# Rescheduled mixer hooks, next-layer squares moved into the gating stage, per-tile input semaphores, transpose-based factor spreading

A Trainium2 kernel in raw Bass, reviewed for correctness before it was run.

## The reference

~~~python
import math
import jax, jax.numpy as jnp
from jax import lax
import numpy as np
D_MODEL = 1024
BATCH = 1
SEQ = 512
DEPTH = 2
D_PLE = 256
D_MIX = D_MODEL
ATTN_WIDTH = D_MIX // 2
N_DIFF_HEADS = 4
DIFF_V_DIM = ATTN_WIDTH // N_DIFF_HEADS
DIFF_QK_DIM = DIFF_V_DIM // 2
CONV_WIDTH = D_MIX - ATTN_WIDTH
N_CONV_GROUPS = 8
CONV_GROUP_DIM = CONV_WIDTH // N_CONV_GROUPS
CONV_K = 3
D_IN = 3 * ATTN_WIDTH + 3 * CONV_WIDTH
D_FF = 2816
Q_BLOCK = 128
EPS = 1e-6
kernel_name = "hymba_diffattn_shortconv_macaron_ple"
def rmsnorm(x, g):
    xf = x.astype(jnp.float32)
    y = xf * lax.rsqrt(jnp.mean(xf * xf, axis=-1, keepdims=True) + EPS)
    return (y * g.astype(jnp.float32)).astype(x.dtype)
def swiglu(x, w_gate, w_up, w_down):
    return (jax.nn.silu(x @ w_gate) * (x @ w_up)) @ w_down
def causal_diff_attention(q, k, v, lam):
    b, s, h, dv = v.shape
    n_blocks = s // Q_BLOCK
    scale = 1.0 / math.sqrt(DIFF_QK_DIM)
    k_pos = jnp.arange(s)
    def block(i):
        start = i * Q_BLOCK
        qb = lax.dynamic_slice_in_dim(q, start, Q_BLOCK, axis=1)
        sc = jnp.einsum('bqhmd,bkhmd->bhmqk', qb, k).astype(jnp.float32) * scale
        q_pos = start + jnp.arange(Q_BLOCK)
        mask = k_pos[None, :] <= q_pos[:, None]
        sc = jnp.where(mask, sc, -jnp.inf)
        a = jax.nn.softmax(sc, axis=-1)
        diff = a[:, :, 0] - lam * a[:, :, 1]
        return jnp.einsum('bhqk,bkhe->bqhe', diff.astype(v.dtype), v)
    out = lax.map(block, jnp.arange(n_blocks))
    return jnp.transpose(out, (1, 0, 2, 3, 4)).reshape(b, s, h, dv)
def causal_dwconv(u, w, bias):
    c = u.shape[-1]
    y = lax.conv_general_dilated(
        u, w[:, None, :].astype(u.dtype), window_strides=(1,),
        padding=[(CONV_K - 1, 0)], dimension_numbers=('NWC', 'WIO', 'NWC'),
        feature_group_count=c)
    return y + bias
def setup_inputs(seed: int = 0) -> dict:
    key = jax.random.key(seed)
    ks = iter(jax.random.split(key, 32))
    def nrm(shape, scale):
        return jax.random.normal(next(ks), shape, jnp.float32) * scale
    def gain(shape):
        return 1.0 + nrm(shape, 0.01)
    return {
        "x": nrm((BATCH, SEQ, D_MODEL), 1.0),
        "p": nrm((DEPTH, BATCH, SEQ, D_PLE), 1.0),
        "ffn1_norm": gain((DEPTH, D_MODEL)),
        "ffn1_w_gate": nrm((DEPTH, D_MODEL, D_FF), D_MODEL ** -0.5),
        "ffn1_w_up": nrm((DEPTH, D_MODEL, D_FF), D_MODEL ** -0.5),
        "ffn1_w_down": nrm((DEPTH, D_FF, D_MODEL), D_FF ** -0.5),
        "mix_norm": gain((DEPTH, D_MODEL)),
        "w_in": nrm((DEPTH, D_MODEL, D_IN), D_MODEL ** -0.5),
        "q_norm": gain((DEPTH, DIFF_QK_DIM)),
        "k_norm": gain((DEPTH, DIFF_QK_DIM)),
        "lambda_q1": nrm((DEPTH, DIFF_QK_DIM), 0.1),
        "lambda_k1": nrm((DEPTH, DIFF_QK_DIM), 0.1),
        "lambda_q2": nrm((DEPTH, DIFF_QK_DIM), 0.1),
        "lambda_k2": nrm((DEPTH, DIFF_QK_DIM), 0.1),
        "attn_out_norm": gain((DEPTH, DIFF_V_DIM)),
        "conv_w": nrm((DEPTH, CONV_K, CONV_WIDTH), CONV_K ** -0.5),
        "conv_b": nrm((DEPTH, CONV_WIDTH), 0.01),
        "conv_out_norm": gain((DEPTH, CONV_WIDTH)),
        "w_out": nrm((DEPTH, D_MIX, D_MODEL), D_MIX ** -0.5),
        "ffn2_norm": gain((DEPTH, D_MODEL)),
        "ffn2_w_gate": nrm((DEPTH, D_MODEL, D_FF), D_MODEL ** -0.5),
        "ffn2_w_up": nrm((DEPTH, D_MODEL, D_FF), D_MODEL ** -0.5),
        "ffn2_w_down": nrm((DEPTH, D_FF, D_MODEL), D_FF ** -0.5),
        "ple_norm": gain((DEPTH, D_MODEL)),
        "ple_w_gate": nrm((DEPTH, D_MODEL, D_MODEL), D_MODEL ** -0.5),
        "ple_w_proj": nrm((DEPTH, D_PLE, D_MODEL), D_PLE ** -0.5),
    }
def reference(x, p, ffn1_norm, ffn1_w_gate, ffn1_w_up, ffn1_w_down,
              mix_norm, w_in, q_norm, k_norm,
              lambda_q1, lambda_k1, lambda_q2, lambda_k2, attn_out_norm,
              conv_w, conv_b, conv_out_norm, w_out,
              ffn2_norm, ffn2_w_gate, ffn2_w_up, ffn2_w_down,
              ple_norm, ple_w_gate, ple_w_proj):
    b, s, _ = x.shape
    splits = [ATTN_WIDTH, 2 * ATTN_WIDTH, 3 * ATTN_WIDTH,
              3 * ATTN_WIDTH + CONV_WIDTH, 3 * ATTN_WIDTH + 2 * CONV_WIDTH]
    for i in range(DEPTH):
        lam_init = 0.8 - 0.6 * math.exp(-0.3 * i)
        x = x + 0.5 * swiglu(rmsnorm(x, ffn1_norm[i]), ffn1_w_gate[i], ffn1_w_up[i], ffn1_w_down[i])
        h = rmsnorm(x, mix_norm[i])
        z = h @ w_in[i]
        q, k, v, g_b, g_c, hc = jnp.split(z, splits, axis=-1)
        q = rmsnorm(q.reshape(b, s, N_DIFF_HEADS, 2, DIFF_QK_DIM), q_norm[i])
        k = rmsnorm(k.reshape(b, s, N_DIFF_HEADS, 2, DIFF_QK_DIM), k_norm[i])
        v = v.reshape(b, s, N_DIFF_HEADS, DIFF_V_DIM)
        lam = (jnp.exp(jnp.sum(lambda_q1[i].astype(jnp.float32) * lambda_k1[i].astype(jnp.float32)))
               - jnp.exp(jnp.sum(lambda_q2[i].astype(jnp.float32) * lambda_k2[i].astype(jnp.float32)))
               + lam_init)
        o = causal_diff_attention(q, k, v, lam)
        o = (rmsnorm(o, attn_out_norm[i]) * (1.0 - lam_init)).reshape(b, s, ATTN_WIDTH)
        yc = g_b * causal_dwconv(g_c * hc, conv_w[i], conv_b[i])
        yc = rmsnorm(yc.reshape(b, s, N_CONV_GROUPS, CONV_GROUP_DIM),
                     conv_out_norm[i].reshape(N_CONV_GROUPS, CONV_GROUP_DIM)).reshape(b, s, CONV_WIDTH)
        x = x + jnp.concatenate([o, yc], axis=-1) @ w_out[i]
        x = x + 0.5 * swiglu(rmsnorm(x, ffn2_norm[i]), ffn2_w_gate[i], ffn2_w_up[i], ffn2_w_down[i])
        gate = jax.nn.sigmoid(rmsnorm(x, ple_norm[i]) @ ple_w_gate[i])
        x = x + gate * (p[i] @ ple_w_proj[i])
    return x
_drawn_inputs = setup_inputs
def setup_inputs(seed=0):
    import zlib
    import numpy as np
    out = dict(_drawn_inputs(seed))
    spreads = {}
    factors = {'ffn1_norm': 7.353,
     'mix_norm': 3.337,
     'q_norm': 8.0,
     'k_norm': 8.0,
     'lambda_k1': 3.253,
     'attn_out_norm': 64.0,
     'conv_b': 57.368,
     'conv_out_norm': 62.807,
     'ffn2_norm': 8.0,
     'ple_norm': 64.0}
    for name, (base, spread) in spreads.items():
        noise = np.random.default_rng([zlib.crc32(name.encode()), seed]).standard_normal(out[name].shape)
        drawn = base * np.exp(spread * noise) if base else spread * noise
        out[name] = __import__('jax').numpy.asarray(drawn.astype(out[name].dtype))
    for name, factor in factors.items():
        out[name] = (out[name] * factor).astype(out[name].dtype)
    return out
~~~

## The kernel before

This version passed the check below.

Parts that the change does not touch are left out, as marked.

~~~python
from contextlib import ExitStack
import math
import numpy as np
import concourse.bass as bass
from concourse import mybir
P = 128
T = 512
D = 1024
KD = D // P
D_FF = 2816
LAYERS = 2
D_PLE = 256
KP = D_PLE // P
HEADS = 4
QK = 64
EPS = 1e-6
PARTS = (12, 10)
assert sum(PARTS) * P == D_FF
PLE_BLOCKS = KD + KP
MIX = ([(k, 0) for k in "qkv"] + [(k, 1) for k in "qkv"] + [(k, 0) for k in "chb"]
       + [(k, 2) for k in "qkv"] + [(k, 1) for k in "chb"] + [(k, 3) for k in "qkv"]
       + [(k, 2) for k in "chb"] + [(k, 3) for k in "chb"])
COLUMN = {"q": 0, "k": 4, "v": 8, "b": 12, "c": 16, "h": 20}
FFN_CHUNKS = sum(2 * f + KD for f in PARTS)
AT_FFN = (0, FFN_CHUNKS + len(MIX) + KD)
AT_MIX = FFN_CHUNKS
AT_OUT = AT_MIX + len(MIX)
AT_PLE = AT_FFN[1] + FFN_CHUNKS
CHUNKS = AT_PLE + KD
RAW = 4
BLOCKS = max(PARTS)
G_FFN1, G_MIX, G_FFN2, G_PLE = (KD * s for s in range(4))
G_Q = 4 * KD
G_K = G_Q + 1
G_O = G_K + 1
G_CB = G_O + 1
G_CN = G_CB + 4
G_CW = G_CN + 4
GAINS = G_CW + 12
RESID = 4
NORMS = RESID + 4 * HEADS
def lambda_init(layer):
    return 0.8 - 0.6 * math.exp(-0.3 * layer)
def mix_hooks():
    places = []
    def put(chunk, block, task, head):
        places.append((chunk, block, len(places), task, head))
    for h in range(HEADS):
        b = MIX.index(("q", h))
        late = h == 0
        put(b + 1 + late, 3 - 3 * late, "q_sum", h)
        put(b + 2, 1 + 3 * late, "q_spread", h)
        put(b + 2, 2 + 3 * late, "k_sum", h)
        put(b + 2 + late, 7 * (1 - late), "k_spread", h)
        put(b + 3, 5, "v_turn", h)
        for i, (c, k) in enumerate([(3, 3), (3, 7), (4, 4), (5, 1)]):
            put(b + c, k, "score", (h, i))
        for i, (c, k) in enumerate([(4, 2), (4, 7), (5, 4), (5, 6)]):
            put(b + c, k, "turn", (h, i))
        put(b + 6, 1, "attend", h)
        put(b + 6, 6, "o_sum", h)
        put(b + 7, 2, "o_spread", h)
        c = MIX.index(("c", h))
        put(c + 3, 3, "c_sum", h)
        put(c + 3, 6, "c_spread", h)
    hooks = {}
    for chunk, block, _, task, head in sorted(places):
        hooks.setdefault(chunk, []).append((block, task, head))
    return hooks
HOOKS = mix_hooks()
_ORDER = [(t[0], h) for c in sorted(HOOKS) for _, t, h in HOOKS[c] if t.endswith("_sum")]
_SPREADS = [(t[0], h) for c in sorted(HOOKS) for _, t, h in HOOKS[c] if t.endswith("_spread")]
assert _ORDER == _SPREADS and len(_ORDER) == 4 * HEADS
NORM_AT = {name: 2 + i for i, name in enumerate(_ORDER)}
RESID_AT = (0, 1, NORMS - 2, NORMS - 1)
Y_AT = {name: i for i, name in enumerate(n for n in _ORDER if n[0] in "oc")}
CONV_STEPS = 4
def build(nc, w_gu, w_down, w_mix, w_out, w_ple, x_in, p_in, vec_in, lam_in, out):
    f32, f32r = mybir.dt.float32, mybir.dt.float32r
    ALU, ACT, AX = mybir.AluOpType, mybir.ActivationFunctionType, mybir.AxisListType
    ctx = ExitStack()
    with ctx:
        def sb(name, cols, dt=f32):
            return ctx.enter_context(nc.sbuf_tensor(name, [P, cols], dt))
        def bank(name, banks=1):
            return ctx.enter_context(nc.psum_tensor(name, [P, banks * T], f32))
        def sem(name):
            return ctx.enter_context(nc.semaphore(name))
# ... lines 89 to 95 left out
        rstd = sb("rstd", T)
        square_sum = sb("square_sum", T)
        square = sb("square", T)
        square_x = square
        std, inv = sb("std", 8), sb("inv", 8)
        inv_wide = sb("inv_wide", T)
        tmp_a, tmp_b, tmp_c, tmp_d = (sb(f"tmp_{c}", T) for c in "abcd")
        q_t = [sb(f"q_t{s}", T) for s in range(2)]
# ... lines 104 to 112 left out
        row_top, row_max, row_sum, row_inv = (sb(f"row_{s}", 2) for s in ("top", "max", "sum", "inv"))
        ident, causal = sb("ident", P), sb("causal", P)
        ones2, halves = sb("ones2", 2), sb("halves", 2)
        eps = sb("eps", 1)
        vecs, gain = sb("vecs", LAYERS * GAINS), sb("gain", GAINS)
# ... lines 118 to 120 left out
        neg_lam, neg_lam_now = sb("neg_lam", LAYERS), sb("neg_lam_now", 1)
        p_raw = exps
        acc = [bank(f"acc{s}") for s in range(2)]
        scores = bank("scores", 2)
        turned = bank("turned")
        values = bank("values")
        sums = bank("sums")
        spread = bank("spread")
        raw_loaded = [sem(f"raw_loaded{s}") for s in range(RAW)]
        x_loaded, consts_loaded, p_loaded, out_stored = (
            sem(s) for s in ("x_loaded", "consts_loaded", "p_loaded", "out_stored"))
        zeroed, consts_ready, setup_step, lam_exp_ready, gain_scaled, gain_ready = (
            sem(s) for s in ("zeroed", "consts_ready", "setup_step", "lam_exp_ready", "gain_scaled", "gain_ready"))
        hi_split = sem("hi_split")
        lo_split = sem("lo_split")
        group_done = sem("group_done")
        drained = sem("drained")
        x_done = sem("x_done")
        h_hi_done, h_lo_done = sem("h_hi_done"), sem("h_lo_done")
        sq_x_done, sq_x_added = sem("sq_x_done"), sem("sq_x_added")
        square_done, sums_done, std_done, inv_done, wide_done, spread_done, norm_used = (
            sem(s) for s in ("square_done", "sums_done", "std_done", "inv_done", "wide_done", "spread_done", "norm_used"))
        silu_done, inner_done, a_hi_done, a_lo_done = (
            sem(s) for s in ("silu_done", "inner_done", "a_hi_done", "a_lo_done"))
        v_turned, v_rows_ready = sem("v_turned"), sem("v_rows_ready")
        scores_done, masked, max_done, max_ready, exp_done, inv_step, diff_step, diff_ready = (
            sem(s) for s in ("scores_done", "masked", "max_done", "max_ready", "exp_done", "inv_step", "diff_step", "diff_ready"))
        turn_done, diff_t_ready, attended, o_ready = (
            sem(s) for s in ("turn_done", "diff_t_ready", "attended", "o_ready"))
        conv_step, conv_done = sem("conv_step"), sem("conv_done")
        y_hi_done, y_lo_done = sem("y_hi_done"), sem("y_lo_done")
        p_hi_done, p_lo_done = sem("p_hi_done"), sem("p_lo_done")
        sigmoid_done, gated = sem("sigmoid_done"), sem("gated")
        def tile(t, k, n=1):
            return t[:, k * T:(k + n) * T]
        def dyn(t, k):
            return t[:, bass.ds(k * T, T)]
        def inner(l, f, part, t):
            return (2 * l + f) * sum(PARTS) + sum(PARTS[:part]) + t
        def ahead(turn, j):
            return (turn, j + 2) if j < 2 else (turn + 1, j - 2)
        block = ctx.enter_context(nc.Block())
        @block.sync
        def _(sp):
            def load(slot, src):
                sp.dma_start(raw[slot][:, 0:src.shape[-1]], src).then_inc(raw_loaded[slot], 16)
            def load_section(l, at, count, source):
                with sp.Fori(0, count // RAW) as i:
                    for j in range(RAW):
                        sp.wait_ge(lo_split, l * CHUNKS + at + RAW * i + j - RAW + 1)
                        load(j, source(RAW * i + j))
            sp.dma_start(vecs[:, :], vec_in).then_inc(consts_loaded, 16)
            sp.dma_start(lam_vecs[:, :], lam_in.partition_broadcast(P)).then_inc(consts_loaded, 16)
            for k in range(KD):
                sp.dma_start(tile(x, k), x_in[:, k * T:(k + 1) * T]).then_inc(x_loaded, 16)
            sp.sem_inc(p_loaded, 16)
            for semaphore in raw_loaded:
                sp.sem_inc(semaphore, 16 * CHUNKS // RAW)
            with sp.Fori(1, LAYERS + 1) as l:
                sp.wait_ge(p_lo_done, l)
                sp.wait_ge(diff_ready, l * 4 * HEADS)
                sp.dma_start(p_raw[:, :], p_in[l - 1, :, :]).then_inc(p_loaded, 16)
                for f in range(2):
                    at, done = AT_FFN[f], 0
                    for part, tiles in enumerate(PARTS):
                        load_section(l, at, 2 * tiles, lambda n: w_gu[l - 1, f, 2 * done + n, :, :])
                        at += 2 * tiles
                        load_section(l, at, KD, lambda n: w_down[part][l - 1, f, n, :, :])
                        at += KD
                        done += tiles
                    if f == 0:
                        load_section(l, AT_MIX, len(MIX), lambda n: w_mix[l - 1, n, :, :])
                        load_section(l, AT_OUT, KD, lambda n: w_out[l - 1, n, :, :])
                load_section(l, AT_PLE, KD, lambda n: w_ple[l - 1, n, :, :])
            for k in range(KD):
                sp.wait_ge(x_done, LAYERS * KD + k + 1)
                sp.dma_start(out[:, k * T:(k + 1) * T], tile(x, k)).then_inc(out_stored, 16)
            sp.wait_ge(out_stored, 16 * KD)
        @block.gpsimd
        def _(pool):
            pool.memset(ident[:, :], 0.0).then_inc(zeroed, 1)
            pool.memset(causal[:, :], 0.0).then_inc(zeroed, 1)
            pool.memset(ones2[:, :], 1.0).then_inc(consts_ready, 1)
            pool.memset(halves[:, :], 0.0).then_inc(zeroed, 1)
            pool.memset(eps[:, :], EPS).then_inc(consts_ready, 1)
# ... lines 206 to 216 left out
        CONSTS = 7
        @block.tensor
        def _(pe):
            def passes(to, k, slot, right_hi, right_lo, start, stop):
                hi, lo = w_hi[slot][:, k * P:(k + 1) * P], w_lo[slot][:, k * P:(k + 1) * P]
                pe.matmul(to, hi, right_lo, start=start, stop=False)
                pe.matmul(to, hi, right_hi, start=False, stop=False)
                return pe.matmul(to, lo, right_hi, start=False, stop=stop)
            def group(l, turn, j, right, blocks, tile_ready=None, hooks=()):
                n = l * CHUNKS + 4 * turn + j
# ... lines 227 to 229 left out
                for k in range(blocks):
                    if tile_ready:
                        tile_ready(k)
                    ins = passes(acc[j % 2][:, :], k, j % 2, tile(right[0], k), tile(right[1], k),
                                 k == 0, k == blocks - 1)
                    if k == blocks - 1:
                        ins.then_inc(group_done, 1)
                    while hooks and hooks[0][0] <= k:
                        hooks.pop(0)[1]()
            def column_sums(nu, of, which, ready, count):
                pe.wait_ge(ready, count)
                pe.wait_ge(std_done, nu)
                for j in range(4):
                    ins = pe.matmul(sums[:, 2 * j:2 * j + 2], of[:, j * P:(j + 1) * P], which[:, :],
                                    start=True, stop=True)
                ins.then_inc(sums_done, 1)
            def spread_factors(nu):
                pe.wait_ge(wide_done, nu + 1)
                pe.wait_ge(norm_used, nu)
                for j in range(4):
                    ins = pe.matmul(spread[:, j * P:(j + 1) * P], inv_wide[:, j * P:(j + 1) * P], ident[:, :],
                                    start=True, stop=True)
                ins.then_inc(spread_done, 1)
            def resid_hooks(l, s):
                nu = l * NORMS + RESID_AT[s]
                return ([(KD - 1, lambda: column_sums(nu, square_sum, ones2, sq_x_added, (l * RESID + s + 1) * (KD - 1)))],
                        [(3, lambda: spread_factors(nu))])
            def h_ready(l, s):
                return lambda k: pe.wait_ge(h_lo_done, (l * RESID + s) * KD + k + 1)
            def section(l, turn, turns, right, blocks, ready=None, hooks=((), ())):
                if ready:
                    for j in range(4):
                        group(l, turn, j, right, blocks, tile_ready=ready if j == 0 else None,
                              hooks=hooks[j] if j < 2 else ())
                with pe.Fori(1 if ready else 0, turns) as i:
                    for j in range(4):
                        group(l, turn + i, j, right, blocks)
            def ffn(l, f):
                turn = AT_FFN[f] // 4
                for part, tiles in enumerate(PARTS):
                    if part == 0:
                        section(l, turn, tiles // 2, (h_hi, h_lo), KD, ready=h_ready(l, 2 * f),
# ... lines 272 to 275 left out
                    section(l, turn, KD // 4, (a_hi, a_lo), tiles,
                            ready=lambda k: pe.wait_ge(a_lo_done, inner(l, f, part, k) + 1))
                    turn += KD // 4
            def mix_task(l, task, head):
# ... lines 280 to 283 left out
                if task.endswith("_sum"):
                    at = NORM_AT[task[0], h]
                    column_sums(l * NORMS + at, square, ones2 if task == "o_sum" else halves,
                                square_done, l * 4 * HEADS + at - 2 + 1)
                elif task.endswith("_spread"):
                    spread_factors(l * NORMS + NORM_AT[task[0], h])
                elif task == "v_turn":
                    pe.wait_ge(drained, l * CHUNKS + AT_MIX + MIX.index(("v", h)) + 1)
                    pe.wait_ge(o_ready, c)
                    for j in range(4):
                        ins = pe.transpose(values[:, j * P:(j + 1) * P], v_t[:, j * P:(j + 1) * P], ident[:, :])
                    ins.then_inc(v_turned, 1)
                elif task == "score":
                    pe.wait_ge(norm_used, l * NORMS + NORM_AT["k", h] + 1)
                    pe.wait_ge(exp_done, e)
                    n = P * (i + 1)
                    for m in range(2):
                        rows = slice(QK * m, QK * (m + 1))
                        ins = pe.matmul(scores[:, m * T:m * T + n], q_t[s][rows, i * P:(i + 1) * P],
                                        k_t[s][rows, 0:n], start=True, stop=True)
                    ins.then_inc(scores_done, 1)
                elif task == "turn":
                    pe.wait_ge(diff_ready, e + 1)
                    pe.wait_ge(diff_t_ready, e)
                    for j in range(i + 1):
                        at = diff_at[i] + j * P
                        ins = pe.transpose(turned[:, j * P:(j + 1) * P], diff[:, at:at + P], ident[:, :])
                    ins.then_inc(turn_done, 1)
                elif task == "attend":
                    pe.wait_ge(v_rows_ready, c + 1)
                    pe.wait_ge(diff_t_ready, 4 * c + 4)
                    for j in range(4):
                        ins = pe.matmul(values[:, j * P:T], v_rows[s][:, j * P:(j + 1) * P],
                                        diff_t[:, j * T + j * P:(j + 1) * T], start=j == 0, stop=j == 3)
                    ins.then_inc(attended, 1)
            def mixer_hooks(l, c):
                return [(k, lambda task=task, head=head: mix_task(l, task, head)) for k, task, head in HOOKS.get(c, [])]
# ... lines 321 to 331 left out
            def embed(l):
                def both(turn, j, **how):
# ... lines 334 to 339 left out
                    for k in range(KP):
                        passes(scores[:, (j % 2) * T:(j % 2 + 1) * T], KD + k, j % 2, tile(p_hi, k), tile(p_lo, k),
                               k == 0, k == KP - 1)
                    group(l, turn, j, (h_hi, h_lo), KD, **how)
# ... lines 344 to 365 left out
                embed(l)
        @block.scalar
        def _(act):
            def split(l, turn, j, blocks):
                w = blocks * P
                act.wait_ge(raw_loaded[j], 16 * (l * (CHUNKS // RAW) + turn + 1))
                act.activation(w_hi[j % 2][:, 0:w], raw[j][:, 0:w], ACT.Copy).then_inc(hi_split, 1)
            def result(l, turn, j):
                act.wait_ge(group_done, l * CHUNKS + 4 * turn + j + 1)
            def norm_tile(l, s, k, gain_at):
                if k == 0:
                    act.wait_ge(std_done, l * NORMS + RESID_AT[s])
                elif k > 1:
                    act.wait_ge(sq_x_added, (l * RESID + s) * (KD - 1) + k - 1)
                to = square_sum if k == 0 else square_x
                act.activation(to[:, :], tile(x, k), ACT.Square).then_inc(sq_x_done, 1)
                act.activation(tile(h_hi, k), tile(x, k), ACT.Copy,
                               scale=gain[:, gain_at + k:gain_at + k + 1]).then_inc(h_hi_done, 1)
            def take_std(nu, width):
                act.wait_ge(sums_done, nu + 1)
                act.wait_ge(inv_done, nu)
                act.activation(std[:, :], sums[:, 0:8], ACT.Sqrt, scale=1.0 / width,
                               bias=eps[:, 0:1]).then_inc(std_done, 1)
            def resid_norm(l, s):
                nu = l * NORMS + RESID_AT[s]
                take_std(nu, D)
                act.wait_ge(spread_done, nu + 1)
                act.activation(rstd[:, :], spread[:, :], ACT.Copy).then_inc(norm_used, 1)
            def ffn(l, f):
                turn = AT_FFN[f] // 4
                for part, tiles in enumerate(PARTS):
                    def two_tiles(i, blocks_next=KD, norm=False):
                        for half in range(2):
                            t = inner(l, f, part, 2 * i + half)
                            gate, up = 2 * half, 2 * half + 1
                            result(l, turn + i, gate)
                            split(l, *ahead(turn + i, gate), blocks_next if half else KD)
                            if norm and half == 0:
                                resid_norm(l, 2 * f)
# ... lines 405 to 407 left out
                            result(l, turn + i, up)
                            split(l, *ahead(turn + i, up), blocks_next if half else KD)
                            act.wait_ge(inner_done, t + 1)
                            act.activation(dyn(a_hi, 2 * i + half), tmp_d[:, :], ACT.Copy).then_inc(a_hi_done, 1)
                    if part == 0:
                        two_tiles(0, norm=True)
                    with act.Fori(1 if part == 0 else 0, tiles // 2 - 1) as i:
                        two_tiles(i)
# ... lines 416 to 429 left out
            def mix_task(l, task, head):
# ... lines 431 to 443 left out
                elif task == "score":
# ... lines 445 to 449 left out
                    for m in range(2):
                        ins = act.activation(exps[:, m * T:m * T + n], scores[:, m * T:m * T + n], ACT.Exp,
                                             scale=QK ** -0.5, bias=row_max[:, m:m + 1],
                                             accum_out=row_sum[:, m:m + 1])
                    ins.then_inc(exp_done, 1)
                elif task == "turn":
                    act.wait_ge(turn_done, e + 1)
# ... lines 457 to 467 left out
            def mixer(l):
                for c, (kind, h) in enumerate(MIX):
                    turn, j = (AT_MIX + c) // 4, c % 4
                    result(l, turn, j)
                    split(l, *ahead(turn, j), KD)
                    if c == 0:
                        resid_norm(l, 1)
# ... lines 475 to 482 left out
            def project(l):
                for m in range(KD):
                    turn, j = (AT_OUT + m) // 4, m % 4
                    result(l, turn, j)
                    split(l, *ahead(turn, j), KD)
                    for _, task, head in HOOKS.get(len(MIX) + m + 1, []):
                        mix_task(l, task, head)
                    act.wait_ge(drained, l * CHUNKS + AT_OUT + m + 1)
                    norm_tile(l, 2, m, G_FFN2)
            def embed(l):
                for m in range(KD):
                    turn, j = (AT_PLE + m) // 4, m % 4
                    result(l, turn, j)
                    if m < KD - 2:
                        split(l, *ahead(turn, j), PLE_BLOCKS)
                    if m == 0:
                        resid_norm(l, 3)
                    act.wait_ge(drained, l * CHUNKS + AT_PLE + m + 1)
                    act.wait_ge(gated, l * KD + m)
                    act.activation(tmp_b[:, :], tmp_a[:, :], ACT.Sigmoid).then_inc(sigmoid_done, 1)
            act.wait_ge(setup_step, 2)
            act.activation(lam_exp[:, :], lam_sum[:, :], ACT.Exp).then_inc(lam_exp_ready, 1)
            act.wait_ge(consts_ready, CONSTS)
            act.wait_ge(x_loaded, 16 * KD)
            for semaphore, count in (
                (hi_split, CHUNKS),
                (h_hi_done, RESID * KD),
                (sq_x_done, RESID * KD),
                (square_done, 4 * HEADS),
                (std_done, NORMS),
                (norm_used, RESID),
                (silu_done, 2 * sum(PARTS)),
                (a_hi_done, 2 * sum(PARTS)),
                (v_rows_ready, HEADS),
                (exp_done, 4 * HEADS),
                (diff_t_ready, 4 * HEADS),
                (o_ready, HEADS),
                (y_hi_done, 2 * HEADS),
                (p_hi_done, 1),
                (sigmoid_done, KD),
            ):
                act.sem_inc(semaphore, count)
            with act.Fori(1, LAYERS + 1) as l:
                act.wait_ge(gain_ready, 2 * l + 2)
                act.wait_ge(group_done, l * CHUNKS)
                for j in range(2):
                    split(l, 0, j, KD)
                for k in range(KD):
                    act.wait_ge(x_done, l * KD)
                    norm_tile(l, 0, k, G_FFN1)
                act.wait_ge(p_loaded, 16 * l + 16)
                act.activation(p_hi[:, :], p_raw[:, :], ACT.Copy).then_inc(p_hi_done, 1)
                ffn(l, 0)
                mixer(l)
                project(l)
                ffn(l, 1)
                embed(l)
        @block.vector
        def _(dve):
            def split(l, turn, j, blocks):
                w = blocks * P
                dve.wait_ge(hi_split, l * CHUNKS + 4 * turn + j + 1)
                dve.wait_ge(raw_loaded[j], 16 * (l * (CHUNKS // RAW) + turn + 1))
                dve.tensor_tensor(w_lo[j % 2][:, 0:w], raw[j][:, 0:w],
                                  w_hi[j % 2][:, 0:w].bitcast(f32), ALU.subtract).then_inc(lo_split, 1)
            def result(l, turn, j):
                dve.wait_ge(group_done, l * CHUNKS + 4 * turn + j + 1)
            def scaled(l, turn, j, to):
                dve.tensor_tensor(to, acc[j % 2][:, :], rstd[:, :], ALU.mult).then_inc(drained, 1)
                return l * CHUNKS + 4 * turn + j + 1
            def into_x(l, turn, j, m, factor):
                dve.scalar_tensor_tensor(out=tile(x, m), in0=acc[j % 2][:, :], scalar=factor, in1=tile(x, m),
                                         op0=ALU.mult, op1=ALU.add).then_inc(drained, 1)
            def norm_tile(l, s, k, gain_at):
                t, added = (l * RESID + s) * KD + k, (l * RESID + s) * (KD - 1) + k - 1
                if k:
                    dve.wait_ge(sq_x_done, t + 1)
                    if k > 1:
                        dve.wait_ge(sq_x_added, added)
                    dve.tensor_tensor(square_sum[:, :], square_sum[:, :], square_x[:, :],
                                      ALU.add).then_inc(sq_x_added, 1)
                dve.wait_ge(h_hi_done, t + 1)
                dve.scalar_tensor_tensor(out=tile(h_lo, k), in0=tile(x, k),
                                         scalar=gain[:, gain_at + k:gain_at + k + 1],
                                         in1=tile(h_hi, k).bitcast(f32), op0=ALU.mult,
                                         op1=ALU.subtract).then_inc(h_lo_done, 1)
            def take_inv(nu):
                dve.wait_ge(std_done, nu + 1)
                dve.reciprocal(inv[:, :], std[:, :]).then_inc(inv_done, 1)
                dve.wait_ge(inv_done, nu + 1)
                dve.wait_ge(spread_done, nu)
                dve.tensor_copy(inv_wide[:, :].rearrange("p (c d) -> p c d", d=QK),
                                inv[:, :].unsqueeze(2).broadcast_to([P, 8, QK])).then_inc(wide_done, 1)
            def resid_norm(l, s):
                take_inv(l * NORMS + RESID_AT[s])
                dve.wait_ge(norm_used, l * NORMS + RESID_AT[s] + 1)
            def ffn(l, f):
                turn = AT_FFN[f] // 4
                for part, tiles in enumerate(PARTS):
                    def two_tiles(i, blocks_next=KD, norm=False):
                        for half in range(2):
                            t = inner(l, f, part, 2 * i + half)
                            gate, up = 2 * half, 2 * half + 1
                            result(l, turn + i, gate)
                            split(l, *ahead(turn + i, gate), blocks_next if half else KD)
                            if norm and half == 0:
                                resid_norm(l, 2 * f)
                            dve.wait_ge(silu_done, t)
                            scaled(l, turn + i, gate, tmp_a[:, :])
                            result(l, turn + i, up)
                            split(l, *ahead(turn + i, up), blocks_next if half else KD)
                            count = scaled(l, turn + i, up, tmp_c[:, :])
                            dve.wait_ge(drained, count)
# ... lines 596 to 602 left out
                    if part == 0:
                        two_tiles(0, norm=True)
                    with dve.Fori(1 if part == 0 else 0, tiles // 2 - 1) as i:
                        two_tiles(i)
# ... lines 607 to 617 left out
                    turn += KD // 4
            def link(l, h, step, ins):
                ins.then_inc(conv_step, 1)
                dve.wait_ge(conv_step, (l * HEADS + h) * CONV_STEPS + step + 1)
            def convolve(l, h):
# ... lines 623 to 626 left out
                for t in (1, 0):
                    link(l, h, 3 - t, dve.scalar_tensor_tensor(out=tmp_c[:, :], in0=u_pad[:, t:T + t], scalar=taps[t],
                                                               in1=tmp_c[:, :], op0=ALU.mult, op1=ALU.add))
            def norm_out(l, kind, h, of, gain_at):
                y = l * 2 * HEADS + Y_AT[kind, h]
                k = h + (HEADS if kind == "c" else 0)
                nu = l * NORMS + NORM_AT[kind, h]
                dve.wait_ge(spread_done, nu + 1)
                dve.wait_ge(y_hi_done, y)
                if kind == "o":
# ... lines 637 to 639 left out
                dve.scalar_tensor_tensor(out=tmp_d[:, :], in0=of[:, :], scalar=gain_at, in1=spread[:, :],
                                         op0=ALU.mult, op1=ALU.mult).then_inc(norm_used, 1)
                dve.wait_ge(norm_used, nu + 1)
                dve.wait_ge(y_hi_done, y + 1)
                dve.tensor_tensor(tile(a_lo, k), tmp_d[:, :], tile(a_hi, k).bitcast(f32),
# ... lines 645 to 668 left out
            def mix_task(l, task, head):
# ... lines 670 to 672 left out
                elif task in ("q_spread", "k_spread"):
                    of, g = (q_t[h % 2], G_Q) if task == "q_spread" else (k_t[h % 2], G_K)
                    dve.wait_ge(spread_done, l * NORMS + NORM_AT[task[0], h] + 1)
                    dve.scalar_tensor_tensor(out=of[:, :], in0=of[:, :], scalar=gain[:, g:g + 1],
                                             in1=spread[:, :], op0=ALU.mult, op1=ALU.mult).then_inc(norm_used, 1)
                elif task == "o_spread":
                    norm_out(l, "o", h, o_t, gain[:, G_O:G_O + 1])
# ... lines 680 to 704 left out
            def project(l):
                for m in range(KD):
                    turn, j = (AT_OUT + m) // 4, m % 4
                    result(l, turn, j)
                    split(l, *ahead(turn, j), KD)
                    for _, task, head in HOOKS.get(len(MIX) + m + 1, []):
                        mix_task(l, task, head)
                    into_x(l, turn, j, m, 1.0)
                    dve.wait_ge(drained, l * CHUNKS + AT_OUT + m + 1)
                    norm_tile(l, 2, m, G_FFN2)
            def embed(l):
                for m in range(KD):
                    turn, j = (AT_PLE + m) // 4, m % 4
                    result(l, turn, j)
                    if m < KD - 2:
                        split(l, *ahead(turn, j), PLE_BLOCKS)
                    if m == 0:
                        resid_norm(l, 3)
                    dve.wait_ge(sigmoid_done, l * KD + m)
                    scaled(l, turn, j, tmp_a[:, :])
                    dve.wait_ge(sigmoid_done, l * KD + m + 1)
                    dve.tensor_tensor(tmp_c[:, :], scores[:, (j % 2) * T:(j % 2 + 1) * T], tmp_b[:, :],
                                      ALU.mult).then_inc(gated, 1)
                    dve.wait_ge(gated, l * KD + m + 1)
                    dve.tensor_tensor(tile(x, m), tile(x, m), tmp_c[:, :], ALU.add).then_inc(x_done, 1)
            dve.wait_ge(consts_loaded, 32)
            pairs = lam_vecs[:, :].rearrange("p (m a d) -> p m a d", a=2, d=QK)
            products = lam_prod[:, :].rearrange("p (m d) -> p m d", d=QK)
            dve.tensor_tensor(products, pairs[:, :, 0, :], pairs[:, :, 1, :], ALU.mult).then_inc(setup_step, 1)
            dve.wait_ge(setup_step, 1)
            dve.tensor_reduce(lam_sum[:, :], products, AX.X, ALU.add).then_inc(setup_step, 1)
            dve.wait_ge(lam_exp_ready, 1)
            for l in range(LAYERS):
                lam, g = neg_lam[:, l:l + 1], vecs[:, l * GAINS + G_O:l * GAINS + G_O + 1]
                dve.tensor_tensor(lam, lam_exp[:, 2 * l + 1:2 * l + 2], lam_exp[:, 2 * l:2 * l + 1],
                                  ALU.subtract).then_inc(setup_step, 1)
                dve.wait_ge(setup_step, 3 + 2 * l)
                dve.tensor_scalar(lam, lam, -lambda_init(l), None, ALU.add).then_inc(setup_step, 1)
                dve.tensor_scalar(g, g, 1.0 - lambda_init(l), None, ALU.mult).then_inc(gain_scaled, 1)
            dve.wait_ge(setup_step, 2 + 2 * LAYERS)
            dve.wait_ge(gain_scaled, LAYERS)
            dve.wait_ge(consts_ready, CONSTS)
            dve.wait_ge(x_loaded, 16 * KD)
            for semaphore, count in (
                (lo_split, CHUNKS),
                (drained, CHUNKS),
                (x_done, KD),
                (h_lo_done, RESID * KD),
                (sq_x_added, RESID * (KD - 1)),
                (inv_done, NORMS),
                (wide_done, NORMS),
                (norm_used, NORMS - RESID),
                (inner_done, 2 * sum(PARTS)),
                (a_lo_done, 2 * sum(PARTS)),
# ... lines 759 to 763 left out
                (diff_ready, 4 * HEADS),
                (conv_step, HEADS * CONV_STEPS),
                (conv_done, HEADS),
                (y_lo_done, 2 * HEADS),
                (p_lo_done, 1),
                (gated, KD),
                (gain_ready, 2),
            ):
                dve.sem_inc(semaphore, count)
            with dve.Fori(1, LAYERS + 1) as l:
                dve.wait_ge(h_hi_done, l * RESID * KD)
                dve.tensor_copy(gain[:, :], vecs[:, bass.ds((l - 1) * GAINS, GAINS)]).then_inc(gain_ready, 1)
                dve.tensor_copy(neg_lam_now[:, :], neg_lam[:, bass.ds(l - 1, 1)]).then_inc(gain_ready, 1)
                dve.wait_ge(gain_ready, 2 * l + 2)
                dve.wait_ge(x_done, l * KD)
                dve.wait_ge(group_done, l * CHUNKS)
                for j in range(2):
                    split(l, 0, j, KD)
                for k in range(KD):
                    norm_tile(l, 0, k, G_FFN1)
                dve.wait_ge(p_hi_done, l + 1)
                dve.tensor_tensor(p_lo[:, :], p_raw[:, :], p_hi[:, :].bitcast(f32), ALU.subtract).then_inc(p_lo_done, 1)
                ffn(l, 0)
                mixer(l)
                project(l)
                ffn(l, 1)
                embed(l)
def blocked(w, tiles_in):
    lead = w.shape[:-2]
    w = w.reshape(*lead, tiles_in, P, w.shape[-1] // P, P)
    n = len(lead)
    w = w.transpose(*range(n), n + 2, n + 1, n, n + 3)
    return np.ascontiguousarray(w.reshape(*lead, w.shape[n], P, tiles_in * P))
def columns(v):
    return v.reshape(LAYERS, -1, P).transpose(0, 2, 1)
def kernel(**inputs):
    import concourse.bacc as bacc
# ... lines 801 to 808 left out
    row = 0
    for part, tiles in enumerate(PARTS):
        arrays[f"w_down{part}"] = np.stack(
            [blocked(a[f"{f}_w_down"][:, row:row + tiles * P], tiles) for f in ("ffn1", "ffn2")], axis=1)
# ... lines 813 to 816 left out
    arrays["w_ple"] = np.concatenate([blocked(a["ple_w_gate"], KD), blocked(a["ple_w_proj"], KP)], axis=-1)
    arrays["x_in"] = a["x"].reshape(T, KD, P).transpose(2, 1, 0).reshape(P, KD * T)
    arrays["p_in"] = a["p"].reshape(LAYERS, T, KP, P).transpose(0, 3, 2, 1).reshape(LAYERS, P, KP * T)
    vec = [columns(a[n]) for n in ("ffn1_norm", "mix_norm", "ffn2_norm", "ple_norm")]
    vec += [columns(np.tile(a[n], (1, 2))) for n in ("q_norm", "k_norm")]
# ... lines 822 to 828 left out
    dram = {name: nc.dram_tensor(name, v.shape, mybir.dt.from_np(v.dtype), kind="ExternalInput").ap()
            for name, v in arrays.items()}
    out = nc.dram_tensor("out", (P, KD * T), mybir.dt.float32, kind="ExternalOutput").ap()
# ... lines 832 to 836 left out
~~~

## The change

The change aims to keep the tensor engine from stalling around the RMS norms. The squares for a layer's first norm are now taken during the previous layer's gating stage (or as each input tile lands), so their column sums can run at block 0 of the first FFN chunk. Mixer hooks are spaced to give the scalar and vector engines more time between steps, and in `norm_tile` the high/low split tiles are produced before the squares. The factor spread uses the PE transpose in place of a matmul with the identity.

~~~diff
--- before.py
+++ after.py
@@ -46,21 +46,22 @@
     def put(chunk, block, task, head):
         places.append((chunk, block, len(places), task, head))
     for h in range(HEADS):
         b = MIX.index(("q", h))
-        late = h == 0
-        put(b + 1 + late, 3 - 3 * late, "q_sum", h)
-        put(b + 2, 1 + 3 * late, "q_spread", h)
-        put(b + 2, 2 + 3 * late, "k_sum", h)
-        put(b + 2 + late, 7 * (1 - late), "k_spread", h)
-        put(b + 3, 5, "v_turn", h)
-        for i, (c, k) in enumerate([(3, 3), (3, 7), (4, 4), (5, 1)]):
+        if h == 0:
+            norms = ((2, 1), (2, 5), (2, 6), (3, 2))
+        else:
+            norms = ((1, 5), (2, 3), (2, 4), (3, 1))
+        for (c, k), task in zip(norms, ("q_sum", "q_spread", "k_sum", "k_spread")):
+            put(b + c, k, task, h)
+        for i, (c, k) in enumerate([(3, 4), (4, 1), (4, 6), (5, 3)]):
             put(b + c, k, "score", (h, i))
-        for i, (c, k) in enumerate([(4, 2), (4, 7), (5, 4), (5, 6)]):
+        put(b + 4, 2, "v_turn", h)
+        for i, (c, k) in enumerate([(4, 3), (5, 1), (5, 6), (6, 4)]):
             put(b + c, k, "turn", (h, i))
-        put(b + 6, 1, "attend", h)
-        put(b + 6, 6, "o_sum", h)
-        put(b + 7, 2, "o_spread", h)
+        put(b + 6, 7, "attend", h)
+        put(b + 7, 2, "o_sum", h)
+        put(b + 7, 7, "o_spread", h)
         c = MIX.index(("c", h))
         put(c + 3, 3, "c_sum", h)
         put(c + 3, 6, "c_spread", h)
     hooks = {}
@@ -126,10 +127,10 @@
         values = bank("values")
         sums = bank("sums")
         spread = bank("spread")
         raw_loaded = [sem(f"raw_loaded{s}") for s in range(RAW)]
-        x_loaded, consts_loaded, p_loaded, out_stored = (
-            sem(s) for s in ("x_loaded", "consts_loaded", "p_loaded", "out_stored"))
+        x_loaded = [sem(f"x_loaded{k}") for k in range(KD)]
+        consts_loaded, p_loaded, out_stored = (sem(s) for s in ("consts_loaded", "p_loaded", "out_stored"))
         zeroed, consts_ready, setup_step, lam_exp_ready, gain_scaled, gain_ready = (
             sem(s) for s in ("zeroed", "consts_ready", "setup_step", "lam_exp_ready", "gain_scaled", "gain_ready"))
         hi_split = sem("hi_split")
         lo_split = sem("lo_split")
@@ -171,9 +172,9 @@
                         load(j, source(RAW * i + j))
             sp.dma_start(vecs[:, :], vec_in).then_inc(consts_loaded, 16)
             sp.dma_start(lam_vecs[:, :], lam_in.partition_broadcast(P)).then_inc(consts_loaded, 16)
             for k in range(KD):
-                sp.dma_start(tile(x, k), x_in[:, k * T:(k + 1) * T]).then_inc(x_loaded, 16)
+                sp.dma_start(tile(x, k), x_in[:, k * T:(k + 1) * T]).then_inc(x_loaded[k], 16)
             sp.sem_inc(p_loaded, 16)
             for semaphore in raw_loaded:
                 sp.sem_inc(semaphore, 16 * CHUNKS // RAW)
             with sp.Fori(1, LAYERS + 1) as l:
@@ -246,15 +247,15 @@
             def spread_factors(nu):
                 pe.wait_ge(wide_done, nu + 1)
                 pe.wait_ge(norm_used, nu)
                 for j in range(4):
-                    ins = pe.matmul(spread[:, j * P:(j + 1) * P], inv_wide[:, j * P:(j + 1) * P], ident[:, :],
-                                    start=True, stop=True)
+                    ins = pe.transpose(spread[:, j * P:(j + 1) * P], inv_wide[:, j * P:(j + 1) * P], ident[:, :])
                 ins.then_inc(spread_done, 1)
             def resid_hooks(l, s):
                 nu = l * NORMS + RESID_AT[s]
-                return ([(KD - 1, lambda: column_sums(nu, square_sum, ones2, sq_x_added, (l * RESID + s + 1) * (KD - 1)))],
-                        [(3, lambda: spread_factors(nu))])
+                return ([(KD - 1 if s else 0,
+                          lambda: column_sums(nu, square_sum, ones2, sq_x_added, (l * RESID + s + 1) * (KD - 1)))],
+                        [(5, lambda: spread_factors(nu))])
             def h_ready(l, s):
                 return lambda k: pe.wait_ge(h_lo_done, (l * RESID + s) * KD + k + 1)
             def section(l, turn, turns, right, blocks, ready=None, hooks=((), ())):
                 if ready:
@@ -371,17 +372,21 @@
                 act.wait_ge(raw_loaded[j], 16 * (l * (CHUNKS // RAW) + turn + 1))
                 act.activation(w_hi[j % 2][:, 0:w], raw[j][:, 0:w], ACT.Copy).then_inc(hi_split, 1)
             def result(l, turn, j):
                 act.wait_ge(group_done, l * CHUNKS + 4 * turn + j + 1)
-            def norm_tile(l, s, k, gain_at):
+            def square_tile(l, s, k):
                 if k == 0:
                     act.wait_ge(std_done, l * NORMS + RESID_AT[s])
                 elif k > 1:
                     act.wait_ge(sq_x_added, (l * RESID + s) * (KD - 1) + k - 1)
                 to = square_sum if k == 0 else square_x
                 act.activation(to[:, :], tile(x, k), ACT.Square).then_inc(sq_x_done, 1)
+            def hi_tile(k, gain_at):
                 act.activation(tile(h_hi, k), tile(x, k), ACT.Copy,
                                scale=gain[:, gain_at + k:gain_at + k + 1]).then_inc(h_hi_done, 1)
+            def norm_tile(l, s, k, gain_at):
+                hi_tile(k, gain_at)
+                square_tile(l, s, k)
             def take_std(nu, width):
                 act.wait_ge(sums_done, nu + 1)
                 act.wait_ge(inv_done, nu)
                 act.activation(std[:, :], sums[:, 0:8], ACT.Sqrt, scale=1.0 / width,
@@ -496,15 +501,20 @@
                     if m < KD - 2:
                         split(l, *ahead(turn, j), PLE_BLOCKS)
                     if m == 0:
                         resid_norm(l, 3)
+                    else:
+                        next_square(l, m - 1)
                     act.wait_ge(drained, l * CHUNKS + AT_PLE + m + 1)
                     act.wait_ge(gated, l * KD + m)
                     act.activation(tmp_b[:, :], tmp_a[:, :], ACT.Sigmoid).then_inc(sigmoid_done, 1)
+                next_square(l, KD - 1)
+            def next_square(l, k):
+                act.wait_ge(x_done, l * KD + k + 1)
+                square_tile(l + 1, 0, k)
             act.wait_ge(setup_step, 2)
             act.activation(lam_exp[:, :], lam_sum[:, :], ACT.Exp).then_inc(lam_exp_ready, 1)
             act.wait_ge(consts_ready, CONSTS)
-            act.wait_ge(x_loaded, 16 * KD)
             for semaphore, count in (
                 (hi_split, CHUNKS),
                 (h_hi_done, RESID * KD),
                 (sq_x_done, RESID * KD),
@@ -521,16 +531,19 @@
                 (p_hi_done, 1),
                 (sigmoid_done, KD),
             ):
                 act.sem_inc(semaphore, count)
+            for k in range(KD):
+                act.wait_ge(x_loaded[k], 16)
+                square_tile(1, 0, k)
             with act.Fori(1, LAYERS + 1) as l:
                 act.wait_ge(gain_ready, 2 * l + 2)
                 act.wait_ge(group_done, l * CHUNKS)
-                for j in range(2):
-                    split(l, 0, j, KD)
+                act.wait_ge(x_done, l * KD)
+                split(l, 0, 0, KD)
                 for k in range(KD):
-                    act.wait_ge(x_done, l * KD)
-                    norm_tile(l, 0, k, G_FFN1)
+                    hi_tile(k, G_FFN1)
+                split(l, 0, 1, KD)
                 act.wait_ge(p_loaded, 16 * l + 16)
                 act.activation(p_hi[:, :], p_raw[:, :], ACT.Copy).then_inc(p_hi_done, 1)
                 ffn(l, 0)
                 mixer(l)
@@ -552,21 +565,24 @@
                 return l * CHUNKS + 4 * turn + j + 1
             def into_x(l, turn, j, m, factor):
                 dve.scalar_tensor_tensor(out=tile(x, m), in0=acc[j % 2][:, :], scalar=factor, in1=tile(x, m),
                                          op0=ALU.mult, op1=ALU.add).then_inc(drained, 1)
-            def norm_tile(l, s, k, gain_at):
-                t, added = (l * RESID + s) * KD + k, (l * RESID + s) * (KD - 1) + k - 1
+            def add_squares(l, s, k):
                 if k:
-                    dve.wait_ge(sq_x_done, t + 1)
+                    dve.wait_ge(sq_x_done, (l * RESID + s) * KD + k + 1)
                     if k > 1:
-                        dve.wait_ge(sq_x_added, added)
+                        dve.wait_ge(sq_x_added, (l * RESID + s) * (KD - 1) + k - 1)
                     dve.tensor_tensor(square_sum[:, :], square_sum[:, :], square_x[:, :],
                                       ALU.add).then_inc(sq_x_added, 1)
-                dve.wait_ge(h_hi_done, t + 1)
+            def lo_tile(l, s, k, gain_at):
+                dve.wait_ge(h_hi_done, (l * RESID + s) * KD + k + 1)
                 dve.scalar_tensor_tensor(out=tile(h_lo, k), in0=tile(x, k),
                                          scalar=gain[:, gain_at + k:gain_at + k + 1],
                                          in1=tile(h_hi, k).bitcast(f32), op0=ALU.mult,
                                          op1=ALU.subtract).then_inc(h_lo_done, 1)
+            def norm_tile(l, s, k, gain_at):
+                lo_tile(l, s, k, gain_at)
+                add_squares(l, s, k)
             def take_inv(nu):
                 dve.wait_ge(std_done, nu + 1)
                 dve.reciprocal(inv[:, :], std[:, :]).then_inc(inv_done, 1)
                 dve.wait_ge(inv_done, nu + 1)
@@ -726,8 +742,11 @@
                     dve.tensor_tensor(tmp_c[:, :], scores[:, (j % 2) * T:(j % 2 + 1) * T], tmp_b[:, :],
                                       ALU.mult).then_inc(gated, 1)
                     dve.wait_ge(gated, l * KD + m + 1)
                     dve.tensor_tensor(tile(x, m), tile(x, m), tmp_c[:, :], ALU.add).then_inc(x_done, 1)
+                    if m:
+                        add_squares(l + 1, 0, m - 1)
+                add_squares(l + 1, 0, KD - 1)
             dve.wait_ge(consts_loaded, 32)
             pairs = lam_vecs[:, :].rearrange("p (m a d) -> p m a d", a=2, d=QK)
             products = lam_prod[:, :].rearrange("p (m d) -> p m d", d=QK)
             dve.tensor_tensor(products, pairs[:, :, 0, :], pairs[:, :, 1, :], ALU.mult).then_inc(setup_step, 1)
@@ -743,9 +762,8 @@
                 dve.tensor_scalar(g, g, 1.0 - lambda_init(l), None, ALU.mult).then_inc(gain_scaled, 1)
             dve.wait_ge(setup_step, 2 + 2 * LAYERS)
             dve.wait_ge(gain_scaled, LAYERS)
             dve.wait_ge(consts_ready, CONSTS)
-            dve.wait_ge(x_loaded, 16 * KD)
             for semaphore, count in (
                 (lo_split, CHUNKS),
                 (drained, CHUNKS),
                 (x_done, KD),
@@ -769,19 +787,22 @@
                 (gated, KD),
                 (gain_ready, 2),
             ):
                 dve.sem_inc(semaphore, count)
+            for k in range(KD):
+                dve.wait_ge(x_loaded[k], 16)
+                add_squares(1, 0, k)
             with dve.Fori(1, LAYERS + 1) as l:
                 dve.wait_ge(h_hi_done, l * RESID * KD)
                 dve.tensor_copy(gain[:, :], vecs[:, bass.ds((l - 1) * GAINS, GAINS)]).then_inc(gain_ready, 1)
                 dve.tensor_copy(neg_lam_now[:, :], neg_lam[:, bass.ds(l - 1, 1)]).then_inc(gain_ready, 1)
                 dve.wait_ge(gain_ready, 2 * l + 2)
                 dve.wait_ge(x_done, l * KD)
                 dve.wait_ge(group_done, l * CHUNKS)
-                for j in range(2):
-                    split(l, 0, j, KD)
+                split(l, 0, 0, KD)
                 for k in range(KD):
-                    norm_tile(l, 0, k, G_FFN1)
+                    lo_tile(l, 0, k, G_FFN1)
+                split(l, 0, 1, KD)
                 dve.wait_ge(p_hi_done, l + 1)
                 dve.tensor_tensor(p_lo[:, :], p_raw[:, :], p_hi[:, :].bitcast(f32), ALU.subtract).then_inc(p_lo_done, 1)
                 ffn(l, 0)
                 mixer(l)
~~~

## The check

The check is the build for the chip, then a run in the instruction-level simulator with its race detector on. The run must end, and the outputs must be finite and agree with the reference within bounds. The ways it can end:

A. it passes
B. a data race: two accesses to the same memory (SBUF, PSUM or DRAM) that nothing orders, a PSUM bank conflict among them
C. a semaphore race: a wait that different increments can meet, or an increment or clear that is not ordered with a wait and can change what the wait sees
D. deadlock or hang: instructions wait on each other for ever, whether the build finds the cycle, the simulator stops, or the run times out
E. NaN or inf turns up in an output or on the way
F. wrong values: finite, but they differ from the reference by more than the check allows
G. a read of memory that was never written or still holds another tile's data, or an access out of bounds
H. the build refuses the kernel: no space, an operand or instruction that the hardware rules do not allow, or a check of the builder such as low-precision accumulation
I. the chip stops the program with an error

## The review, before the run

**Interleaved norms in the mixer (least trust).** With `norms` and the new `o_sum`/`o_spread` places, chunk 10 holds o1 sum (10,2), q2 sum (10,5) and o1 spread (10,7); q2 spread is at (11,3). Chunk 16 does the same with o2 and q3. Before, each sum was followed by its own spread.
- The order of sums still equals the order of spreads, so `assert _ORDER == _SPREADS` holds.
- `sums`: PE waits `std_done, nu`, so o1's sums have been read.
- `std`: ACT waits `inv_done, nu`.
- `inv_wide`: DVE waits `spread_done, nu`. PE's spread of o1 itself waits only for `wide_done` of o1 and `norm_used` of c0, and q2's sums ahead of it wait for q2's squares and o1's `std_done`, none of which needs q2's copy, so there is no cycle.
- `spread`: q2's spread waits for `norm_used` of o1.
- `inv`: q2's `reciprocal` overwrites what o1's `tensor_copy` reads. Only DVE program order separates them; the old chain through `spread_done` is gone here. It is a read followed by a write on one in-order engine, not a stale read, so it should stand.

**The `square` buffer.** The code that squares q, k, o and c is not shown. The old head 0 had both q_sum and k_sum in chunk 2, so squares must either sit in the sum tasks or wait on PE's sums. Both work with o1 before q2. A mixed form, with q squared before the hooks and o squared inside `o_sum`, would deadlock at chunk 10.

**Other mixer buffers.**
- Within one head the order of scores and turns is unchanged: s0 s1 t0 s2 t1 s3 t2 t3.
- `diff`: turn(0,3) and score(1,0) are both at (6,4), and the turn was put first.
- `values`: attend(0) at (6,7) precedes v_turn(1) at (7,2), which waits `o_ready, c`.
- `diff_t`: turn(1,0) at (7,3) follows attend(0).
- `v_t`: v_turn(0) at (4,2) precedes the drain of chunk 5.
- The largest hook block is 7 with KD = 8, and the last chunk is still 24, so every hook fires.

**Early squares.**
- `sq_x_done` starts at 32, and the prologue adds 33 to 40, matching `(l * RESID + s) * KD + k + 1` for l=1, s=0.
- `sq_x_added` starts at 28 and reaches 35. PE waits (4+0+1)*7 = 35.
- In `embed`, ACT squares tile m-1 after `x_done` l*8+m and before sigmoid m. DVE adds it after x add m. The pass over m plus the trailing calls cover tiles 0 to 7 on ACT and additions 1 to 7 on DVE.
- `square_sum` is overwritten for the next layer at m=1. `std_done` must be (l+1)*NORMS, and `resid_norm(l, 3)` at m=0 supplies it, so PE has finished reading.
- `square_x` at k=1 has no direct wait, but the k=0 wait on `std_done` covers the last readers.
- The final trip's extra squares for layer 3 have no later consumer and all their waits are met.

**Order of hi and square.** `hi_tile` now writes `h_hi` before the `std_done` wait. Its PE readers are covered by `group_done` through `result`, or by `group_done, l * CHUNKS` at the top. DVE reads are covered through `h_lo_done` and PE.

**Top of layer.** Chunk 0 is split first and chunk 1 after the tiles on both engines, so `hi_split` and `lo_split` counts keep their order. Group 1 merely waits longer.

**Input loads.** One semaphore per tile, each waited at 16 by both readers before any use. This is sound.

**Transpose.** `inv_wide`, `ident` and `spread` are fp32, and the argument order matches the existing `values` and `turned` transposes. The Trainium skill's PSUM page says transposes write the input dtype uncast, so the result equals the identity product. The four writes go to disjoint columns of one bank, as `values` already does.

**Residual hooks.** Block 5 is below 8 in every section. Chunk 1 of the mixer has no other hook. Column sums at block 0 for s=0 need only squares that DVE finishes before its `lo_tile` calls.

**Numerics.** Tiles are squared and added in the same order, so values should not move.

Chances: A 76, B 9, C 2, D 8, E 1, F 2, G 1, H 1, I 0.

Forecast: A.

## The result

The version failed with a data race.

~~~text
RaceCondition: Single-core race (core 0)
WRITE(inv) without proper synchronization with prior op READ(inv) which is DVE instruction #314, but this WRITE is only synchronized with DVE instructions through #313.
Prior Instruction I-7676 : DVE TensorCopy wait:S[spread_done]>=R[DVE_tmp_7646] out=[dt.float32@inv_wide_set:[[512, 128], [1, 512]]] in=[dt.float32@inv_set:[[8, 128], [1, 8], [0, 64]]]  update:S[wide_done]++1
Current Instruction I-7680 : DVE Reciprocal wait:S[std_done]>=R[DVE_tmp_7677] out=[dt.float32@inv_set:[[8, 128], [1, 8]]] in=[dt.float32@std_set:[[8, 128], [1, 8]]]  update:S[inv_done]++1
~~~

## The repair

A later version passed the same check. Against the failing version:

~~~diff
--- before.py
+++ after.py
@@ -578,18 +578,19 @@
                 dve.scalar_tensor_tensor(out=tile(h_lo, k), in0=tile(x, k),
                                          scalar=gain[:, gain_at + k:gain_at + k + 1],
                                          in1=tile(h_hi, k).bitcast(f32), op0=ALU.mult,
                                          op1=ALU.subtract).then_inc(h_lo_done, 1)
             def norm_tile(l, s, k, gain_at):
                 lo_tile(l, s, k, gain_at)
                 add_squares(l, s, k)
             def take_inv(nu):
                 dve.wait_ge(std_done, nu + 1)
+                dve.wait_ge(wide_done, nu)
                 dve.reciprocal(inv[:, :], std[:, :]).then_inc(inv_done, 1)
                 dve.wait_ge(inv_done, nu + 1)
                 dve.wait_ge(spread_done, nu)
                 dve.tensor_copy(inv_wide[:, :].rearrange("p (c d) -> p c d", d=QK),
                                 inv[:, :].unsqueeze(2).broadcast_to([P, 8, QK])).then_inc(wide_done, 1)
             def resid_norm(l, s):
                 take_inv(l * NORMS + RESID_AT[s])
                 dve.wait_ge(norm_used, l * NORMS + RESID_AT[s] + 1)
             def ffn(l, f):
~~~

## Why

**Where the order was lost.** `take_inv` writes `inv` with `dve.reciprocal(inv[:, :], std[:, :])`. It then reads it with the `tensor_copy` into `inv_wide`, which increments `wide_done`. Inside `take_inv`, the only wait in front of the reciprocal is `dve.wait_ge(std_done, nu + 1)`. The wait that would have covered the previous copy, `dve.wait_ge(spread_done, nu)`, stands after the reciprocal.

That was enough while each norm's spread came before the next norm's sum. In the old hooks, o of head 1 has its sum at (9,6) and its spread at (10,2), and q of head 2 has its sum at (10,3). PE waits `wide_done, nu + 1` in `spread_factors` before it issues the next column sums. DVE itself waits on `spread_done` in the spread task. So the next `std_done` came after the previous copy.

**What the change did.** With `put(b + 7, 2, "o_sum", h)`, `put(b + 7, 7, "o_spread", h)` and the q sum at `(1, 5)`, chunk 10 now runs o1 sum (10,2), q2 sum (10,5), o1 spread (10,7). Chunk 16 does the same with o2 and q3. Counting all the hooks, these are the only two places where a second sum precedes the spread of the first.

**The counts, for layer 1.** `NORMS` is 20. `NORM_AT` gives o1 the number 8 and q2 the number 9, so their `nu` are 28 and 29.
- q2's reciprocal waits for `std_done` 30.
- ACT raises that after `sums_done` 30 and `inv_done` 29. The latter is o1's reciprocal.
- PE's sums for q2 wait for `std_done` 29.
- The completion of o1's copy is `wide_done` 29. PE first waits for it at (10,7), after q2's sums in its program.

So q2's reciprocal is tied to o1's reciprocal but not to the copy that follows it. This fits the message. The prior READ is the TensorCopy, DVE instruction #314, and the Reciprocal is synchronized only through #313, which is presumably o1's reciprocal. The assert `_ORDER == _SPREADS` cannot see this, because both lists keep their order when a sum overtakes a spread.

**The repair.** It is the one line `dve.wait_ge(wide_done, nu)` before the reciprocal. `wide_done` starts at `NORMS`, and each copy adds one. The value `nu` is therefore reached exactly when the copy of norm `nu - 1` has completed. For layer 1's first norm it is 20, which is already met.

The line orders the write after the end of the read, so it is a real ordering and does not merely hide the pair from the checker. It adds no cycle at these places. The copy it waits for is earlier in DVE's program, and that copy waits for its own norm's reciprocal and for an earlier spread, neither of which waits for the new reciprocal.

The repair leaves the moved squares, the per-tile `x_loaded` semaphores, the transposes in `spread_factors` and the `KD - 1 if s else 0` hook as they were. The repaired version passes with them, so none of them had to change.

Moving `dve.wait_ge(spread_done, nu)` above the reciprocal should also order the pair, but would hold it until o1's spread; not run.

**Not settled.** The message names neither layer nor head. The DVE branch that calls `take_inv` for the sum tasks is among the omitted lines.

## On a chip

Harm is not shown. The Trainium skill's page "VectorE: DVE Perf Modes" reports stale data for a read right after a write on the same engine and says the drain is no data-visibility fence, but it measures no write after a read. It describes the next op as waiting until the last input is consumed and the pipe is empty, yet adds that an op that is not held starts earlier, so whether a reciprocal could overwrite `inv` under the copy is open.

## The review in hindsight

The review found the very pair. It wrote that "q2's `reciprocal` overwrites what o1's `tensor_copy` reads" and that "the old chain through `spread_done` is gone here". It then chose another letter with "It is a read followed by a write on one in-order engine, not a stale read, so it should stand."

That assumed, unchecked, that program order on one engine satisfies the race detector for a write after a read. `take_inv` itself argued against leaning on program order. It waits on its own engine's `inv_done, nu + 1` between two neighbouring DVE instructions, there for a read after a write. Every earlier reuse of `inv` also came after a semaphore wait that followed the copy.

With the chain recognised as gone, the remaining step was to ask which semaphore value the reciprocal waits for that implies `wide_done` 29. None does, so B deserved far more than 9. The other closed suspicions agree with the repaired run, which passes with those parts unchanged.

## What to carry to other kernels

When a schedule is reordered, list every single-copy buffer between the stages. For each, find the semaphore wait that orders its next write after its last read, even when both are on the same engine. This race detector does not take program order on the Vector engine as ordering a write after a read. A guard that holds only because another stage used to come in between can go away when stages are interleaved, and an assert that two lists have the same order does not show interleaving.
